# A change to a kernel

A Trainium2 kernel in raw Bass. Each change is traced through the code before it is run; then its result is given, and at the end why.

## The inputs

From the reference program:

~~~python
D_MODEL = 1024
BATCH = 1
SEQ = 1024
DEPTH = 1
CHUNK = 64
D_MIX = D_MODEL
D_CONV = D_MIX // 2
CONV_GROUPS = 8
CONV_WIDTH = 31
HEAD_DIM = 64
N_HEADS = (D_MIX - D_CONV) // HEAD_DIM
N_KV = 2
GROUP = N_HEADS // N_KV
WINDOW = 128
WINDOW_CHUNKS = WINDOW // CHUNK
IN_COLS = 2 * D_CONV + N_HEADS * HEAD_DIM + 2 * N_KV * HEAD_DIM
N_EXPERTS = 32
TOP_K = 4
D_FF = D_MODEL
SWIGLU_LIMIT = 7.0
SWIGLU_ALPHA = 1.702
EXPERT_BLOCK = 128
EPS = 1e-5
kernel_name = "hybrid_conformer_swa_sink_moe_block"
_drawn_inputs = setup_inputs
def setup_inputs(seed: int = 0) -> dict:
    key = jax.random.key(seed)
    ks = jax.random.split(key, 20)
    f32 = jnp.float32
    nrm = lambda k, shape, s: jax.random.normal(k, shape, f32) * s
    return {
        "x": nrm(ks[0], (BATCH, SEQ, D_MODEL), 1.0),
        "norm1_g": 1.0 + nrm(ks[1], (D_MODEL,), 0.02),
        "w_in": nrm(ks[2], (D_MODEL, IN_COLS), D_MODEL ** -0.5),
        "conv_w": nrm(ks[3], (CONV_WIDTH, D_CONV), CONV_WIDTH ** -0.5),
        "conv_b": nrm(ks[4], (D_CONV,), 0.02),
        "conv_ln_g": 1.0 + nrm(ks[5], (D_CONV,), 0.02),
        "conv_ln_b": nrm(ks[6], (D_CONV,), 0.02),
        "q_norm_g": 1.0 + nrm(ks[7], (HEAD_DIM,), 0.02),
        "k_norm_g": 1.0 + nrm(ks[8], (HEAD_DIM,), 0.02),
        "sinks": nrm(ks[9], (N_HEADS,), 1.0),
        "w_out": nrm(ks[10], (D_MIX, D_MODEL), D_MIX ** -0.5),
        "norm2_g": 1.0 + nrm(ks[11], (D_MODEL,), 0.02),
        "router_w": nrm(ks[12], (D_MODEL, N_EXPERTS), D_MODEL ** -0.5),
        "router_b": nrm(ks[13], (N_EXPERTS,), 0.01),
        "w1": nrm(ks[14], (N_EXPERTS, D_MODEL, 2 * D_FF), D_MODEL ** -0.5),
        "b1": nrm(ks[15], (N_EXPERTS, 2 * D_FF), 0.02),
        "w2": nrm(ks[16], (N_EXPERTS, D_FF, D_MODEL), D_FF ** -0.5),
        "b2": nrm(ks[17], (N_EXPERTS, D_MODEL), 0.02),
    }
def setup_inputs(seed=0):
    import zlib
    import numpy as np
    out = dict(_drawn_inputs(seed))
    spreads = {}
    factors = {'q_norm_g': 6.055, 'k_norm_g': 3.577, 'sinks': 4.121, 'b1': 5.498, 'b2': 6.289}
    for name, (base, spread) in spreads.items():
        noise = np.random.default_rng([zlib.crc32(name.encode()), seed]).standard_normal(out[name].shape)
        drawn = base * np.exp(spread * noise) if base else spread * noise
        out[name] = __import__('jax').numpy.asarray(drawn.astype(out[name].dtype))
    for name, factor in factors.items():
        out[name] = (out[name] * factor).astype(out[name].dtype)
    return out
~~~

## The kernel

This version passes the check below. Parts that the changes do not touch are left out, as marked.

~~~python
from contextlib import ExitStack
import numpy as np
import concourse.bass as bass
from concourse import mybir
P = 128
SEQ, D = 1024, 1024
NT = SEQ // P
KD = D // P
D_CONV, WIDTH = 512, 31
CT = D_CONV // P
PAD = WIDTH - 1
HD, NH, NKV = 64, 8, 2
GROUP = NH // NKV
QKV = NH * HD + 2 * NKV * HD
CHUNK = 64
WIN = 3 * CHUNK
NE, TOPK, FF = 32, 4, 1024
MT = FF // P
SLOTS = 256
WIDTHS = [128, 136, 144, 152, 160, 176, 192, 256]
TQ = 64
QMAX = NE + SEQ * TOPK // SLOTS
# ... lines 23 to 25 left out
HALF = 512
def hybrid_block(nc, x, norm1_g, w_in, conv_w, conv_b, conv_ln_g, conv_ln_b, q_norm_g, k_norm_g, sinks,
# ... lines 28 to 33 left out
    rows_d = nc.dram_tensor("token_rows", [SEQ, ROW], f32, kind="Internal").ap()
    with ExitStack() as ctx:
# ... lines 36 to 38 left out
        def sem(name):
            return ctx.enter_context(nc.semaphore(name))
        KW = 256
        arena = sb("arena", [P, 184 * KW + 192])
        def part(kib, *shape):
            at = int(kib * KW)
            n = int(np.prod(shape))
            flat = arena[:, at:at + n]
            if len(shape) == 1:
                return flat
            if len(shape) == 2:
                return flat.rearrange("p (a b) -> p a b", a=shape[0])
            return flat.rearrange("p (a b c) -> p a b c", a=shape[0], b=shape[1])
        w1_sb = part(0, KD, 2 * FF)
        w2_sb = part(64, MT, D)
        xT = part(96, KD, SLOTS)
        act = part(104, MT, SLOTS)
        yT = part(112, KD, SLOTS)
# ... lines 57 to 68 left out
        S = part(9.5, NH, WIN)
        prob = part(15.5, NH, SLOTS)
        PTc = part(23.5, NH, P)
        PTp = part(27.5, NH, CHUNK)
        mask_first = part(29.5, WIN)
        mask_rest = part(30.25, WIN)
        w_qkv = part(32, KD, QKV)
        sigb = part(56, 2, HALF)
        valb = part(60, 2, HALF)
        w_cv = part(64, KD, 2 * D_CONV)
        w_o = part(64, KD, D)
        uT = part(96, KD, SEQ)
        hb = part(96, 4, D)
        vrow = part(112, 2, ROW)
        zT = part(128, CT, PAD + SEQ)
        sqT = part(128, CT, SEQ)
# ... lines 85 to 91 stand in the diff
        xin = part(144.5, NT, D)
        kT = part(176.5, CHUNK + SEQ)
        vv = part(176.5 + 4.25, NT, P)
        rows30 = part(56, P)
        rows_cw = part(56.5, D_CONV)
        rows_b1 = part(13.5, 4, P)
        b2_sb = part(140, D)[0:NE, :]
        rln = part(96, 2, HALF)
        ident = sb("ident", [P, P])
# ... lines 101 to 109 left out
        cols = sb("cols", [P, 32 + CT * WIDTH])
        b1T = sb("b1T", [P, NE * 2 * MT])
        rw = sb("rw", [P, KD, NE])
        sink = sb("sink", [P, NH])
# ... lines 114 to 117 left out
        mx = sb("mx", [P, NH])
        nmx = sb("nmx", [P, NH])
        sd = sb("sd", [P, NH])
        es = sb("es", [P, NH])
        den = sb("den", [P, NH])
        rden = sb("rden", [P, NH])
# ... lines 124 to 153 left out
        gate_cur = sb("gate_cur", [P, 2])
        b1c = sb("b1c", [P, 2 * MT])
        G1, G2, CB, LG, LB, QG, KG, CW = 0, 8, 16, 20, 24, 28, 29, 32
        def col(c):
            return cols[:, c:c + 1]
# ... lines 159 to 165 stand in the diff
        cols_mm, cols_done, b1_mm, b1_done = sem("cols_mm"), sem("cols_done"), sem("b1_mm"), sem("b1_done")
        xsq, xss, xrs, u_ready = sem("xsq"), sem("xss"), sem("xrs"), sem("u_ready")
        ut_mm, ut_act, ut_dve = sem("ut_mm"), sem("ut_act"), sem("ut_dve")
        glu_mm, glu_ev, z_ready = sem("glu_mm"), sem("glu_ev"), sem("z_ready")
        q_mm, kv_mm, q_ev, kv_ev = sem("q_mm"), sem("kv_mm"), sem("q_ev"), sem("kv_ev")
        hss, hrs, qn_ready = sem("hss"), sem("hrs"), sem("qn_ready")
        qt_mm, qt_ev, s_mm, s_ev = sem("qt_mm"), sem("qt_ev"), sem("s_mm"), sem("s_ev")
        m_ready, e_ready, p_ready = sem("m_ready"), sem("e_ready"), sem("p_ready")
# ... lines 174 to 181 stand in the diff
        gt_mm, gt_ev, b2_mm, h2_ready = sem("gt_mm"), sem("gt_ev"), sem("b2_mm"), sem("h2_ready")
        row_out = [sem(f"row_out{i}") for i in range(2)]
        h_out = [sem(f"h_out{i}") for i in range(4)]
        rank_mm, diag_ready, tab_mm, tab_ready = (sem(n) for n in ("rank_mm", "diag_ready", "tab_mm", "tab_ready"))
        w1_in = [sem(f"w1_in{c}") for c in range(2)]
        w2_in = [sem(f"w2_in{c}") for c in range(2)]
        oh_ready, idx_mm, idx_ready, gath_in = sem("oh_ready"), sem("idx_mm"), sem("idx_ready"), sem("gath_in")
        xt_mm, xt_ev, cur_ready = sem("xt_mm"), sem("xt_ev"), sem("cur_ready")
        hid_mm, hid_free, g1_ready, sg_ready, sg_free, act_ready = (sem(n) for n in (
            "hid_mm", "hid_free", "g1_ready", "sg_ready", "sg_free", "act_ready"))
        y_mm, yT_ev, yt_mm, yt_ev = sem("y_mm"), sem("yT_ev"), sem("yt_mm"), sem("yt_ev")
        added = [sem(f"added{i}") for i in range(2)]
        pool_past = sem("pool_past")
# ... lines 195 to 200 stand in the diff
            sp.dma_start(rows_d[t * P:(t + 1) * P, :], vrow[:, t % 2, :]).then_inc(row_out[t % 2], 16)
            sp.wait_ge(h2_ready, t + 1)
            sp.dma_start(out2[t * P:(t + 1) * P, :], hb[:, t % 4, :]).then_inc(h_out[t % 4], 16)
        def expert(w, e):
            return w[e] if isinstance(e, int) else w[ds(e, 1), :, :].rearrange("e a b -> (e a) b")
        def load_w1(sp, c, e):
            src = expert(w1, e)
            for side in range(2):
                lo = side * FF + c * HALF
                sp.dma_start(w1_sb[:, :, lo:lo + HALF],
                             src[:, lo:lo + HALF].rearrange("(k p) n -> p k n", p=P)).then_inc(w1_in[c], 16)
        def load_w2(sp, c, e):
            src = expert(w2, e)
            sp.dma_start(w2_sb[:, :, c * HALF:(c + 1) * HALF],
                         src[:, c * HALF:(c + 1) * HALF].rearrange("(k p) n -> p k n", p=P)).then_inc(w2_in[c], 16)
        @block.sync
        def _(sp):
            for t in range(NT):
                sp.dma_start(xin[:, t, :], x2[t * P:(t + 1) * P, :]).then_inc(x_in[t], 16)
            sp.wait_ge(rows_in, 16 * N_ROWS)
            for h in range(2):
                sp.dma_start(w_cv[:, 4 * h:4 * h + 4, :],
# ... lines 223 to 229 stand in the diff
                sp.dma_start(w_o[g * HD:(g + 1) * HD, CT:KD, :],
                             w_out[lo:lo + GROUP * HD, :].rearrange("(j p) n -> p j n", p=HD)).then_inc(wo_in, 16)
            sp.wait_ge(pt_ev, 3 * NT)
            sp.wait_ge(o_mm, NT)
            sp.wait_ge(z_ready, 2 * CT)
            for c in range(2):
                load_w1(sp, c, 0)
            sp.wait_ge(var_mm, 2)
            sp.dma_start(b2_sb, b2).then_inc(b2_in, 16)
            for t in range(NT):
                if t >= 2:
                    sp.wait_ge(h_ready, t - 1)
                sp.dma_start(xh[:, t % 2, :], x2[t * P:(t + 1) * P, :]).then_inc(xh_in[t % 2], 16)
                if t >= 2:
                    store_rows(sp, t - 2)
            for t in range(NT - 2, NT):
                store_rows(sp, t)
            sp.wait_ge(wo_mm, 2 * NT)
            sp.wait_ge(gath_in, 32)
            for c in range(2):
                load_w2(sp, c, 0)
            sp.wait_ge(tab_ready, 1)
            n_pass = sp.value_load(tabI[0:1, 4 * TQ:4 * TQ + 1], min_val=NE, max_val=QMAX)
            with sp.Fori(1, n_pass) as q:
                e = sp.value_load(tabI[0:1, ds(q, 1)], min_val=0, max_val=NE - 1)
                for c in range(2):
                    sp.wait_ge(hid_mm, q * MT + (4 * c + 4 - MT))
                    load_w1(sp, c, e)
                for c in range(2):
                    sp.wait_ge(y_mm, q * KD + (4 * c + 4 - KD))
                    load_w2(sp, c, e)
# ... lines 261 to 274 left out
        def _(pool):
            own = [0]
            def link(ins):
                own[0] += 1
                ins.then_inc(pool_own, 1)
                pool.wait_ge(pool_own, own[0])
            def rsqrt_mean(dst, src, n, done):
                w = src.shape[-1]
                link(pool.tensor_scalar(src, src, 1.0 / n, EPS, ALU.mult, ALU.add))
                pool.tensor_tensor(dst, src, mhalf[:, 0:w], ALU.pow).then_inc(done, 1)
            link(pool.memset(ident[:], 0.0))
            link(pool.affine_select(out=ident[:], in_=ident[:], compare_op=ALU.not_equal, fill=1.0, base=0,
# ... lines 287 to 289 left out
            link(pool.memset(zT[:, :, 0:PAD], 0.0))
# ... lines 291 to 294 left out
            link(pool.memset(ones_ln[:], 1.0 / D_CONV))
# ... lines 296 to 298 left out
            link(pool.memset(kT[:, 0:CHUNK], 0.0))
            link(pool.memset(prob, 0.0))
            link(pool.memset(mask_rest, 0.0))
            for lo, base, step in ((0, 2 * CHUNK - 1, -1), (CHUNK, -CHUNK, 1)):
                link(pool.affine_select(out=mask_rest[lo:lo + CHUNK, :], in_=mask_rest[lo:lo + CHUNK, :],
                                        compare_op=ALU.is_ge, fill=NEG, base=base, pattern=[[step, WIN]],
                                        channel_multiplier=0))
            link(pool.affine_select(out=mask_first, in_=mask_rest, compare_op=ALU.is_ge, fill=NEG, base=-CHUNK,
                                    pattern=[[1, WIN]], channel_multiplier=0))
            for dst, pattern, cm in ((iota_s[:], [[1, SLOTS]], 0), (iota_e[:], [[1, NE]], 0),
# ... lines 309 to 311 left out
                link(pool.iota(dst, pattern=pattern, base=0, channel_multiplier=cm,
                               allow_small_or_imprecise_dtypes=True))
            for i, n in enumerate(WIDTHS[:-1]):
                pool.memset(limits[:, i:i + 1], float(n))
            link(pool.iota(first_rows[:], pattern=[[2, 2]], base=0, channel_multiplier=1))
            pool.sem_inc(consts, 1)
            def glu(i):
                pool.wait_ge(glu_ev, 2 * (i + 1))
# ... lines 320 to 332 stand in the diff
            for i in range(2):
                pool.wait_ge(row_out[i], 16 * (NT // 2))
            gather(pool, 1)
            for i in range(4):
                pool.wait_ge(h_out[i], 16 * (NT // 4))
# ... lines 338 to 360 left out
        def act_pass(a, q, over):
            q8 = a.snap(q * 8)
            q2 = a.snap(q * 2)
            for m in range(MT):
                a.wait_ge(g1_ready, q8 + m + 1)
                a.wait_ge(sg_free, q8 + m + 1)
                a.activation(sg[:, m % 2, :], g1[:, m % 2, :], ACT.Sigmoid, scale=ALPHA).then_inc(sg_ready, 1)
            def take_yT(d):
                a.wait_ge(y_mm, q8 + d + 1)
                a.activation(yT[:, d, :], bank[2 + d % 2][:, 0:SLOTS], ACT.Copy).then_inc(yT_ev, 1)
            def take_y(b):
# ... lines 372 to 376 left out
                lo = b * HALF
                a.activation(ytok[:, 0, lo:lo + HALF], bank[4 + b][:], ACT.Copy, scale=gate_cur[:, 0:1])
                a.activation(ytok[:, 1, lo:lo + HALF], bank[7][:], ACT.Copy, scale=gate_cur[:, 1:2]
                             ).then_inc(yt_ev, 1)
            def take_rows(b):
                a.wait_ge(yt_mm, q2 + b + 1)
                a.sem_inc(y_mm, KD // 2)
# ... lines 384 to 387 left out
                a.activation(ytok[:, 0, b * HALF:(b + 1) * HALF], bank[4 + b][:], ACT.Copy,
                             scale=gate_cur[:, 0:1]).then_inc(yt_ev, 1)
                a.sem_inc(yT_ev, KD // 2)
# ... lines 391 to 401 left out
        def _(a):
            own = [0]
            def link(ins):
                own[0] += 1
                ins.then_inc(act_own, 1)
                a.wait_ge(act_own, own[0])
            def rows(v, n):
                return v.rearrange("(r c) -> r c", r=n)
            as_rows = [(rows30[0:8, :], rows(norm1_g, 8)), (rows30[8:16, :], rows(norm2_g, 8)),
# ... lines 411 to 414 left out
                       (rows_cw[0:WIDTH, :], conv_w)]
            small = [(rows_b1, b1.rearrange("e (m c) -> (e m) c", c=P).rearrange("(g r) c -> r g c", r=P)),
                     (rw[:], router_w.rearrange("(k p) e -> p k e", p=P)),
                     (sink[:], rows(sinks, 1).to_broadcast([P, NH])),
                     (rb[:], rows(router_b, 1).to_broadcast([P, NE]))]
            assert len(as_rows) == N_ROWS and len(small) == N_SMALL
            for dst, src in as_rows:
                a.dma_start(dst, src).then_inc(rows_in, 16)
# ... lines 423 to 427 left out
            for dst, src in small:
                a.dma_start(dst, src).then_inc(small_in, 16)
            a.wait_ge(cols_done, 1)
            for g in range(0, 2 * KD, 2):
                h, k = divmod(g, KD)
# ... lines 433 to 449 stand in the diff
                a.activation(sq[:, 0:HALF], bank[4][:], ACT.Square).then_inc(q_ev, 1)
            def take_kv(s):
                a.wait_ge(kv_mm, s + 1)
                if s >= 1:
                    a.wait_ge(qn_ready, s)
                a.activation(qs[:, HALF:HALF + P], bank[5][:, 0:P], ACT.Copy)
                a.activation(sq[:, HALF:HALF + P], bank[5][:, 0:P], ACT.Square)
                a.activation(vv[:, s, :], bank[5][:, P:2 * P], ACT.Copy).then_inc(kv_ev, 1)
            def take_qT(s):
                a.wait_ge(qt_mm, s + 1)
                a.activation(qT, bank[6][:].rearrange("p (j q) -> p j q", j=GROUP), ACT.Copy, scale=col(QG))
                a.activation(kT[:, CHUNK + s * P:CHUNK + (s + 1) * P], bank[7][:, 0:P], ACT.Copy, scale=col(KG)
                             ).then_inc(qt_ev, 1)
            def exps(s):
                a.wait_ge(m_ready, s + 1)
# ... lines 465 to 470 stand in the diff
                    a.activation(PTc[:, g * GROUP:(g + 1) * GROUP, :],
                                 bank[g][:].rearrange("p (j q) -> p j q", j=GROUP), ACT.Copy).then_inc(pt_ev, 1)
                a.wait_ge(pt_mm, 3 * s + 3)
                a.activation(PTp, bank[2][:].rearrange("p (j q) -> p j q", j=NH), ACT.Copy).then_inc(pt_ev, 1)
            def take_o(s):
# ... lines 476 to 494 stand in the diff
                h, c = divmod(i, CT)
                a.wait_ge(cen_done, i + 1)
                a.activation(sqT[:, c, h * HALF:(h + 1) * HALF], cT[:, c, h * HALF:(h + 1) * HALF], ACT.Square
                             ).then_inc(csq_done, 1)
            for h in range(2):
                a.wait_ge(lvar, h + 1)
                a.activation(rln[:, h, :], rln[:, h, :], ACT.Sqrt).then_inc(lrs, 1)
# ... lines 502 to 512 stand in the diff
                    a.wait_ge(h_sq, t)
                a.activation(hsq, hb[:, t % 4, :], ACT.Square, accum_out=ss[:, 2, t:t + 1]
                             ).then_inc(h_sq, 1)
            def take_vT(t):
                if t >= 1:
                    a.wait_ge(lg_mm, t)
                for b in range(2):
                    a.wait_ge(vt_mm, 2 * t + b + 1)
                    a.activation(vT[:, 4 * b:4 * b + 4, :], bank[4 + b][:].rearrange("p (k q) -> p k q", k=4),
                                 ACT.Copy).then_inc(vt_ev, 1)
            def gate_exp(t):
                a.wait_ge(lg_neg, t + 1)
                a.activation(eg[:], lg[:], ACT.Exp, bias=gs[:, 0:1]).then_inc(eg_ready, 1)
            def take_GT(t):
                a.wait_ge(gt_mm, t + 1)
                a.activation(GT[:], bank[7][0:NE, 0:P], ACT.Copy).then_inc(gt_ev, 1)
# ... lines 529 to 540 left out
            for i in range(4):
                a.wait_ge(xt_mm, i + 1)
                for k in (2 * i, 2 * i + 1):
                    last = a.activation(xT[:, k, :], bank[6][:, (k % 2) * SLOTS:(k % 2 + 1) * SLOTS], ACT.Copy,
                                        scale=col(G2 + k))
# ... lines 546 to 553 left out
        def dve_pass(v, q, e, e_next, prep, one_hots, take_idx, take_xT):
# ... lines 555 to 557 left out
            def link(ins):
                own[0] += 1
                ins.then_inc(dve_loop, 1)
                v.wait_ge(dve_loop, q32 + own[0])
# ... lines 562 to 571 left out
            def hidden_b(m):
# ... lines 573 to 575 left out
                v.tensor_tensor(tt[:, r, :], g1[:, r, :], sg[:, r, :], ALU.mult).then_inc(dve_loop, 1)
                v.wait_ge(dve_loop, q32 + own[0])
                v.sem_inc(sg_free, 1)
                v.scalar_tensor_tensor(act[:, m, :], l1[:, r, :], 1.0 - LIMIT, tt[:, r, :], ALU.max, ALU.mult
# ... lines 580 to 605 left out
        def _(v):
            own = [0]
            def link(ins):
                own[0] += 1
                ins.then_inc(dve_own, 1)
                v.wait_ge(dve_own, own[0])
            for t in range(NT):
                v.wait_ge(xrs, t + 1)
                v.tensor_scalar(xin[:, t, :], xin[:, t, :], rs[:, 0, t:t + 1], None, ALU.mult).then_inc(u_ready, 1)
                if t == 0:
                    v.wait_ge(cols_mm, 1)
                    v.tensor_copy(cols[:, 0:30], bank[4][:, 0:30])
                    v.tensor_copy(cols[:, CW:CW + CT * WIDTH], bank[4][:, CW:CW + CT * WIDTH]).then_inc(cols_done, 1)
            v.wait_ge(cols_done, 1)
            for g in range(1, 2 * KD, 2):
                h, k = divmod(g, KD)
                v.wait_ge(ut_mm, g + 1)
                v.tensor_scalar(uT[:, k, h * HALF:(h + 1) * HALF], bank[7][:], col(G1 + k), None, ALU.mult
                                ).then_inc(ut_dve, 1)
            v.wait_ge(b1_mm, 1)
            link(v.tensor_copy(b1T[:], bank[5][:]))
            b1v = b1T[:].rearrange("p (e s) -> p e s", e=NE)
            v.tensor_scalar_add(b1v[:, :, MT:], b1v[:, :, MT:], 1.0)
# ... lines 629 to 644 stand in the diff
                                ).then_inc(hss, 1)
                some_taps(1)
                v.wait_ge(hrs, s + 1)
                if s >= 1:
                    v.wait_ge(qt_mm, s)
                r = rs[:, 1, 0:10]
                v.tensor_tensor(qn[:, 0:GROUP], qs[:, 0:HALF].rearrange("p (g j d) -> p j g d", g=NKV, j=GROUP),
                                r[:, 0:NH].rearrange("p (g j) -> p j g", g=NKV).unsqueeze(3)
                                .to_broadcast([P, GROUP, NKV, HD]), ALU.mult)
                v.tensor_tensor(qn[:, GROUP], qs[:, HALF:HALF + P].rearrange("p (g d) -> p g d", g=NKV),
                                r[:, NH:10].unsqueeze(2).to_broadcast([P, NKV, HD]), ALU.mult).then_inc(qn_ready, 1)
            def softmax_a(s):
                m = (mask_first if s == 0 else mask_rest).unsqueeze(1).to_broadcast([P, 2, WIN])
                if s >= 1:
                    v.wait_ge(p_ready, s)
                for b in range(4):
                    v.wait_ge(s_mm, 4 * s + b + 1)
                    ins = v.scalar_tensor_tensor(S[:, 2 * b:2 * b + 2, :],
                                                 bank[b][:, 0:2 * WIN].rearrange("p (h w) -> p h w", h=2),
                                                 HD ** -0.5, m, ALU.mult, ALU.add)
                    ins.then_inc(s_ev, 1)
                v.wait_ge(s_ev, 4 * s + 4)
                link(v.tensor_reduce(mx[:], S, AX.X, ALU.max))
                link(v.tensor_tensor(mx[:], mx[:], sink[:], ALU.max))
                v.tensor_scalar_mul(nmx[:], mx[:], -1.0)
                v.tensor_tensor(sd[:], sink[:], mx[:], ALU.subtract).then_inc(m_ready, 1)
# ... lines 671 to 694 stand in the diff
                t_ = cT[:, c, h * HALF:(h + 1) * HALF]
                v.tensor_tensor(t_, t_, bank[6 + h][:], ALU.subtract).then_inc(cen_done, 1)
            for h in range(2):
                v.wait_ge(var_mm, h + 1)
                v.tensor_scalar_add(rln[:, h, :], bank[6 + h][:], EPS).then_inc(lvar, 1)
            for i in range(2 * CT):
                h, c = divmod(i, CT)
                if c == 0:
                    v.wait_ge(lrs, h + 1)
# ... lines 704 to 714 stand in the diff
                    v.wait_ge(h_out[t % 4], 16 * (t // 4))
                for b in range(2):
                    v.wait_ge(wo_mm, 2 * t + b + 1)
                    last = v.tensor_tensor(hb[:, t % 4, b * HALF:(b + 1) * HALF], bank[mixed_bank(t) + b][:],
                                           xh[:, t % 2, b * HALF:(b + 1) * HALF], ALU.add)
                last.then_inc(h_ready, 1)
            def norm_v(t):
# ... lines 722 to 724 left out
                v.tensor_scalar(vrow[:, t % 2, 0:D], hb[:, t % 4, :], rs[:, 2, t:t + 1], None, ALU.mult
                                ).then_inc(v_ready, 1)
            def route(t):
# ... lines 728 to 734 left out
                for k in range(1, TOPK):
                    dst = Mf[:, t, :] if k == TOPK - 1 else mk[:, k % 2, :]
                    link(v.scalar_tensor_tensor(dst, iota_e[:], ixf[:, k:k + 1], mk[:, (k - 1) % 2, :],
# ... lines 738 to 740 left out
                link(v.tensor_tensor(gg[:], eg[:], Mf[:, t, :], ALU.mult))
                link(v.tensor_reduce(gs[:, 1:2], gg[:], AX.X, ALU.add))
                link(v.reciprocal(gs[:, 2:3], gs[:, 1:2]))
                v.tensor_scalar(vrow[:, t % 2, D:ROW], gg[:], gs[:, 2:3], None, ALU.mult).then_inc(gate_ready, 1)
            def add_b2(t):
                v.wait_ge(b2_mm, t + 1)
                for b in range(2):
                    t_ = hb[:, t % 4, b * HALF:(b + 1) * HALF]
                    last = v.tensor_tensor(t_, t_, bank[4 + b][:], ALU.add)
# ... lines 750 to 761 left out
            link(v.tensor_tensor(rka[:], tokid[:].unsqueeze(2).to_broadcast([P, NT, NE]), pos[:], ALU.subtract))
            link(v.tensor_tensor(rka[:], rka[:], nE[:].unsqueeze(1).to_broadcast([P, NT, NE]), ALU.add))
            link(v.tensor_tensor(rkd[:], pos[:], rka[:], ALU.subtract))
            link(v.tensor_tensor(rkd[:], rkd[:], Mf[:], ALU.mult))
# ... lines 766 to 774 left out
            def take_idx():
                halves = idf[:].rearrange("p (h c) -> p c h", c=2)
                return v.tensor_copy(idf[:], bank[6][:, 0:4]), lambda: v.scalar_tensor_tensor(
                    idx_next[:], halves[:, 0], float(P), halves[:, 1], ALU.mult, ALU.add)
# ... lines 779 to 793 left out
            link(v.tensor_tensor(tb[:, 1, :], tb[:, 0, :], last_pass, ALU.mult))
# ... lines 795 to 813 left out
            v.tensor_scalar(diag[:, 0:TQ], of_pass, t1(TIER), None, ALU.mult).then_inc(diag_ready, 1)
# ... lines 815 to 857 left out
        def pe_pass(pe, q, n, halves, slots_to_tokens, trans_x):
            mm = pe.matmul
# ... lines 860 to 862 left out
            for m in range(MT):
# ... lines 864 to 866 left out
                for side in range(2):
                    lo = side * FF + m * P
# ... lines 869 to 875 left out
            def down(d, ms):
# ... lines 877 to 880 left out
                for m in ms:
                    if d == 0 or (d == 1 and m == MT - 1):
                        pe.wait_ge(act_ready, q8 + m + 1)
                    last = mm(bank[2 + d % 2][:, 0:n],
# ... lines 885 to 888 left out
            def trans_y(d):
# ... lines 890 to 895 left out
                pe.transpose(bank[4 + d // 4][:, c:c + P], yT[:, d, 0:P], ident[:])
                last = pe.transpose(bank[7][:, c:c + P], yT[:, d, P:], ident[:])
                if d % 4 == 3:
                    last.then_inc(yt_mm, 1)
            def down_rows(b, ms):
# ... lines 901 to 903 left out
                for m in ms:
                    if b == 0:
                        pe.wait_ge(act_ready, q8 + m + 1)
                    last = mm(bank[4 + b][:], act[:, m, 0:P], w2_sb[:, m, b * HALF:(b + 1) * HALF],
# ... lines 908 to 910 left out
            if n == P:
# ... lines 912 to 914 left out
                trans_x(q4, 0, halves)
                down_rows(0, range(4, 7))
                trans_x(q4, 1, halves)
                down_rows(0, [7])
                down_rows(1, range(2))
                trans_x(q4, 2, halves)
                down_rows(1, range(2, 4))
                trans_x(q4, 3, halves)
# ... lines 923 to 949 left out
        def _(pe):
            mm = pe.matmul
            pe.wait_ge(ident_ready, 1)
            pe.wait_ge(rows_in, 16 * N_ROWS)
            pe.transpose(bank[4][:, 0:30], rows30[0:30, :], ident[0:30, 0:30])
            for c in range(CT):
                last = pe.transpose(bank[4][:, CW + c * WIDTH:CW + (c + 1) * WIDTH], rows_cw[0:WIDTH, c * P:(c + 1) * P],
                                    ident[0:WIDTH, 0:WIDTH])
            last.then_inc(cols_mm, 1)
            for g in range(2 * KD):
                h, k = divmod(g, KD)
                if k == 0:
                    pe.wait_ge(u_ready, 4 * (h + 1))
                if g >= 2:
                    pe.wait_ge(ut_act if g % 2 == 0 else ut_dve, g // 2)
                for t in range(4):
                    last = pe.transpose(bank[6 + g % 2][:, t * P:(t + 1) * P], xin[:, 4 * h + t, k * P:(k + 1) * P],
# ... lines 967 to 1001 stand in the diff
                    pe.wait_ge(b1_done, 1)
                else:
                    pe.wait_ge(kv_ev, s)
                for k in range(KD):
                    last = mm(bank[5][:, 0:2 * P], uT[:, k, s * P:(s + 1) * P], w_qkv[:, k, HALF:QKV], start=k == 0,
                              stop=k == KD - 1)
                last.then_inc(kv_mm, 1)
            def trans_q(s):
                pe.wait_ge(qn_ready, s + 1)
                if s >= 1:
                    pe.wait_ge(qt_ev, s)
# ... lines 1013 to 1023 stand in the diff
                    if s >= 1 and b == 3:
                        pe.wait_ge(o_ev, s)
                    for h in (2 * b, 2 * b + 1):
                        g, j = divmod(h, GROUP)
                        last = mm(bank[b][:, (h % 2) * WIN:(h % 2 + 1) * WIN], qT[g * HD:(g + 1) * HD, j, :],
                                  kT[g * HD:(g + 1) * HD, s * P:s * P + WIN], start=True, stop=True)
                    last.then_inc(s_mm, 1)
            def trans_p(s):
                pe.wait_ge(p_ready, s + 1)
                for g in range(NKV):
# ... lines 1034 to 1039 stand in the diff
                last.then_inc(pt_mm, 1)
            def weigh_v(s):
                pe.wait_ge(pt_ev, 3 * s + 3)
                for g in range(NKV):
                    o = bank[3][g * HD:(g + 1) * HD, :]
                    last = mm(o, vv[:, s, g * HD:(g + 1) * HD], PTc[:, g * GROUP:(g + 1) * GROUP, :],
                              start=True, stop=s == 0)
                    if s >= 1:
                        last = mm(o.rearrange("p (j q) -> p j q", j=GROUP)[:, :, 0:CHUNK],
# ... lines 1049 to 1051 left out
            def out_half(t, part_):
# ... lines 1053 to 1063 left out
                for b in range(2):
                    for i in range(CT):
                        src = (aT if part_ == 0 else cT)[:, i, t * P:(t + 1) * P]
                        k = i + (CT if part_ == 0 else 0)
                        last = mm(bank[mixed_bank(t) + b][:], src, w_o[:, k, b * HALF:(b + 1) * HALF],
                                  start=part_ == 0 and i == 0, stop=part_ == 1 and i == CT - 1)
                    if part_ == 1:
                        last.then_inc(wo_mm, 1)
            proj_kv(0)
            proj_q(0)
            for s in ATTN:
# ... lines 1075 to 1088 stand in the diff
            def channel_sum(src, ready, done):
                for h in range(2):
                    ready(h)
                    for c in range(CT):
                        last = mm(bank[6 + h][:], ones_ln[:], src[:, c, h * HALF:(h + 1) * HALF], start=c == 0,
                                  stop=c == CT - 1)
# ... lines 1095 to 1097 left out
            channel_sum(cT, lambda h: pe.wait_ge(qt_ev, NT), mean_mm)
            trans_p(NT - 1)
            weigh_v(NT - 1)
            channel_sum(sqT, lambda h: pe.wait_ge(csq_done, CT * (h + 1)), var_mm)
            out_half(1, 0)
            out_half(2, 0)
            def trans_gates(u):
                pe.wait_ge(gate_ready, u + 1)
                pe.wait_ge(lvar, 2)
                pe.transpose(bank[7][0:NE, 0:P], vrow[:, u % 2, D:ROW], ident[:]).then_inc(gt_mm, 1)
            def gates_b2(u):
# ... lines 1109 to 1114 left out
                for b in range(2):
                    last = mm(bank[4 + b][:], GT[:], b2_sb[:, b * HALF:(b + 1) * HALF], start=True, stop=True)
                last.then_inc(b2_mm, 1)
            for t in range(NT + 1):
# ... lines 1119 to 1121 left out
                if 1 <= t <= NT:
# ... lines 1123 to 1128 left out
                    for b in range(2):
                        if u >= 1:
                            pe.wait_ge(vt_ev, 2 * u)
                        for k in range(4):
                            c = 4 * b + k
                            last = pe.transpose(bank[4 + b][:, k * P:(k + 1) * P],
                                                vrow[:, u % 2, c * P:(c + 1) * P], ident[:])
                        last.then_inc(vt_mm, 1)
                if t < NT:
                    if t == 0:
                        pe.wait_ge(mix_ready, CT)
                    if t == NT // 2:
                        pe.wait_ge(mix_ready, 2 * CT)
# ... lines 1142 to 1144 left out
                if 1 <= t <= NT:
                    u = t - 1
                    pe.wait_ge(vt_ev, 2 * u + 2)
                    if u == 0:
                        pe.wait_ge(lvar, 2)
                    else:
                        pe.wait_ge(lg_neg, u)
                    for k in range(KD):
                        last = mm(bank[6][:, 0:NE], vT[:, k, :], rw[:, k, :], start=k == 0, stop=k == KD - 1)
# ... lines 1154 to 1158 left out
            for t in range(NT + 1):
                for u in range(min(t, NT - 1) + 1):
                    own_tile = u == t
                    last = mm(bank[0][:, t * NE:(t + 1) * NE], tri_b[:] if own_tile else ones_b[:], Mb[:, u, :],
                              start=u == 0, stop=u == min(t, NT - 1))
            last.then_inc(rank_mm, 1)
            def slots_to_tokens(n):
                pe.wait_ge(oh_ready, n)
                for h in range(2):
                    for t in range(NT):
                        last = mm(bank[6][:, 2 * h:2 * h + 2], onehot[:, t, h * P:(h + 1) * P], tokcode[:, t, :],
# ... lines 1170 to 1183 left out
            mm(bank[1][:, 0:TQ], ones_f[:], diag[:, 0:TQ], start=True, stop=True).then_inc(tab_mm, 1)
# ... lines 1185 to 1188 left out
            mm(bank[1][:, 0:5 * TQ + 4], ones_f[:], diag[:], start=True, stop=True).then_inc(tab_mm, 1)
# ... lines 1190 to 1228 left out
~~~

## The check

Each version is built for the chip and then run in the instruction-level simulator with its race detector on. The run must end, and the outputs must be finite and agree with the reference within bounds. A version can fail by a data race, a semaphore race, a deadlock, NaN or inf, wrong values, a read of memory that it has not written, or a refusal by the build. The simulator fills memory that was never written with NaN and refuses most reads of bytes that still belong to an earlier tile. The race detector takes semaphore waits and drains, with what follows from them, as order. Queue order serves between TensorE's matmuls and transposes, except in the row-tile case below; on another engine it does not order a compute instruction's write after an earlier compute instruction's read, whatever the distance. It also counts as data races, when nothing orders them, two engines on one PSUM bank and 32-partition quadrant, reads included; two matmuls from different row tiles of one tiling mode into one bank and quadrant; and two Pool instructions in which different Q7 cores both read or both write the same 16 partitions, the cores being counted from each operand's start partition. A wait on an engine's compute instruction covers its earlier compute instructions. Most reads of SBUF or PSUM bytes last written under another tensor's name are refused, padding included.

## Change 1, to the kernel above

~~~diff
--- before.py
+++ after.py
@@ -85,7 +85,6 @@
         xh = part(128, 2, D)
         vT = part(136, KD, P)
         sqx = part(24, D)
-        sigl = part(121, 2, HALF)
         hsq = part(121, D)
         cT = part(144.5, CT, SEQ)
         aT = part(160.5, CT, SEQ)
@@ -159,7 +158,7 @@
         bank = [ctx.enter_context(nc.psum_tensor(f"bank{b}", [P, HALF], f32)) for b in range(8)]
         x_in = [sem(f"x_in{t}") for t in range(NT)]
         wcv_in, wqkv_in, wo_in = sem("wcv_in"), sem("wqkv_in"), sem("wo_in")
-        first_tap = sem("first_tap")
+        first_tap, gate_mm, val_mm, rden_ready = (sem(n) for n in ("first_tap", "gate_mm", "val_mm", "rden_ready"))
         rows_in, small_in = sem("rows_in"), sem("small_in")
         xh_in = [sem(f"xh_in{i}") for i in range(2)]
         b2_in, ident_ready, consts = sem("b2_in"), sem("ident_ready"), sem("consts")
@@ -174,8 +173,7 @@
         pt_mm, pt_ev, o_mm, o_ev = sem("pt_mm"), sem("pt_ev"), sem("o_mm"), sem("o_ev")
         conv_done, mean_mm, cen_done, csq_done, var_mm = (sem(n) for n in (
             "conv_done", "mean_mm", "cen_done", "csq_done", "var_mm"))
-        lvar, lrs, cn_done, sil_act, mix_ready = (sem(n) for n in (
-            "lvar", "lrs", "cn_done", "sil_act", "mix_ready"))
+        lvar, lrs, cn_done, mix_ready = (sem(n) for n in ("lvar", "lrs", "cn_done", "mix_ready"))
         wo_mm, h_ready, h_sq, h_rs, v_ready = (sem(n) for n in ("wo_mm", "h_ready", "h_sq", "h_rs", "v_ready"))
         vt_mm, vt_ev, lg_mm, lg_neg, eg_ready, gate_ready, mask_ready = (sem(n) for n in (
             "vt_mm", "vt_ev", "lg_mm", "lg_neg", "eg_ready", "gate_ready", "mask_ready"))
@@ -195,6 +193,9 @@
         dve_own, act_own, pool_own, dve_loop = sem("dve_own"), sem("act_own"), sem("pool_own"), sem("dve_loop")
         N_ROWS, N_SMALL = 10, 4
         ATTN = range(NT)
+        EARLY, UNITS = 2, 2 * CT
+        def unit_of(s):
+            return EARLY + s if EARLY + s < UNITS else None
         block = ctx.enter_context(nc.Block())
         def store_rows(sp, t):
             sp.wait_ge(gate_ready, t + 1)
@@ -223,7 +224,7 @@
                              w_in[512 * h:512 * h + 512, 0:2 * D_CONV].rearrange("(k p) n -> p k n", p=P)
                              ).then_inc(wcv_in, 16)
             sp.dma_start(w_qkv, w_in[:, 2 * D_CONV:].rearrange("(k p) n -> p k n", p=P)).then_inc(wqkv_in, 16)
-            sp.wait_ge(glu_mm, 2 * CT)
+            sp.wait_ge(val_mm, UNITS - EARLY)
             sp.dma_start(w_o[:, 0:CT, :], w_out[0:D_CONV, :].rearrange("(k p) n -> p k n", p=P)).then_inc(wo_in, 16)
             for g in range(NKV):
                 lo = D_CONV + g * GROUP * HD
@@ -320,13 +321,19 @@
                 c, h = divmod(i, 2)
                 pool.tensor_tensor(zT[:, c, PAD + h * HALF:PAD + (h + 1) * HALF], sigb[:, i % 2, :],
                                    valb[:, i % 2, :], ALU.mult).then_inc(z_ready, 1)
-            for i in range(2 * CT):
-                glu(i)
-            for s in range(NT):
+            def qk_rsqrt(s):
                 pool.wait_ge(hss, s + 1)
                 if s >= 1:
                     pool.wait_ge(qn_ready, s)
                 rsqrt_mean(rs[:, 1, 0:10], ss[:, 1, 0:10], HD, hrs)
+            for i in range(EARLY):
+                glu(i)
+            qk_rsqrt(0)
+            for s in ATTN:
+                if s + 1 < NT:
+                    qk_rsqrt(s + 1)
+                if unit_of(s) is not None:
+                    glu(unit_of(s))
             for t in range(NT):
                 pool.wait_ge(h_sq, t + 1)
                 rsqrt_mean(rs[:, 2, t:t + 1], ss[:, 2, t:t + 1], D, h_rs)
@@ -433,17 +440,21 @@
                 a.wait_ge(ut_mm, g + 1)
                 a.activation(uT[:, k, h * HALF:(h + 1) * HALF], bank[6][:], ACT.Copy, scale=col(G1 + k)
                              ).then_inc(ut_act, 1)
-            for i in range(2 * CT):
-                a.wait_ge(glu_mm, i + 1)
+            def take_gate(i, src):
                 if i >= 2:
                     a.wait_ge(z_ready, i - 1)
-                a.activation(sigb[:, i % 2, :], bank[2 * (i % 2) + 1][:], ACT.Sigmoid).then_inc(glu_ev, 1)
-                a.activation(valb[:, i % 2, :], bank[2 * (i % 2)][:], ACT.Copy).then_inc(glu_ev, 1)
-                if i % 2 == 1:
-                    c = i // 2
-                    a.wait_ge(z_ready, i + 1)
-                    a.activation(cT[:, c, :], zT[:, c, 0:SEQ], ACT.Identity, scale=col(CW + c * WIDTH), bias=col(CB + c)
-                                 ).then_inc(first_tap, 1)
+                a.activation(sigb[:, i % 2, :], src[:], ACT.Sigmoid).then_inc(glu_ev, 1)
+            def take_val(i, src):
+                a.activation(valb[:, i % 2, :], src[:], ACT.Copy).then_inc(glu_ev, 1)
+            def tap_zero(i):
+                c, h = divmod(i, 2)
+                a.wait_ge(z_ready, i + 1)
+                a.activation(cT[:, c, h * HALF:(h + 1) * HALF], zT[:, c, h * HALF:(h + 1) * HALF], ACT.Identity,
+                             scale=col(CW + c * WIDTH), bias=col(CB + c)).then_inc(first_tap, 1)
+            for i in range(EARLY):
+                a.wait_ge(glu_mm, i + 1)
+                take_gate(i, bank[2 * i + 1])
+                take_val(i, bank[2 * i])
             def take_q(s):
                 a.wait_ge(q_mm, s + 1)
                 a.activation(qs[:, 0:HALF], bank[4][:], ACT.Copy)
@@ -465,6 +476,13 @@
                 for h in range(NH):
                     a.activation(S[:, h, :], S[:, h, :], ACT.Exp, bias=nmx[:, h:h + 1], accum_out=den[:, h:h + 1])
                 a.activation(es[:], sd[:], ACT.Exp).then_inc(e_ready, 1)
+            def normalize(s):
+                a.wait_ge(rden_ready, s + 1)
+                if s >= 1:
+                    a.wait_ge(pt_mm, 3 * s)
+                for h in range(NH):
+                    last = a.activation(prob[:, h, CHUNK:], S[:, h, :], ACT.Copy, scale=rden[:, h:h + 1])
+                last.then_inc(p_ready, 1)
             def take_PT(s):
                 for g in range(NKV):
                     a.wait_ge(pt_mm, 3 * s + g + 1)
@@ -476,19 +494,33 @@
                 a.wait_ge(o_mm, s + 1)
                 a.activation(aT[:, :, s * P:(s + 1) * P], bank[3][:].rearrange("p (j q) -> p j q", j=GROUP), ACT.Copy
                              ).then_inc(o_ev, 1)
+            tap_zero(0)
             take_kv(0)
+            tap_zero(1)
             take_q(0)
             for s in ATTN:
                 if s + 1 < NT:
                     take_kv(s + 1)
                 take_qT(s)
                 if s >= 1:
-                    take_PT(s - 1)
+                    if unit_of(s - 1) is not None:
+                        tap_zero(unit_of(s - 1))
+                    exps(s - 1)
+                    normalize(s - 1)
+                if unit_of(s) is not None:
+                    a.wait_ge(gate_mm, s + 1)
+                    take_gate(unit_of(s), bank[2])
                 if s + 1 < NT:
                     take_q(s + 1)
                 if s >= 1:
+                    take_PT(s - 1)
+                if unit_of(s) is not None:
+                    a.wait_ge(val_mm, s + 1)
+                    take_val(unit_of(s), bank[7])
+                if s >= 1:
                     take_o(s - 1)
-                exps(s)
+            exps(NT - 1)
+            normalize(NT - 1)
             take_PT(NT - 1)
             take_o(NT - 1)
             for i in range(2 * CT):
@@ -502,11 +534,8 @@
             for i in range(2 * CT):
                 h, c = divmod(i, CT)
                 a.wait_ge(cn_done, i + 1)
-                if i >= 2:
-                    a.wait_ge(mix_ready, i - 1)
                 src = cT[:, c, h * HALF:(h + 1) * HALF]
-                a.activation(sigl[:, i % 2, :], src, ACT.Sigmoid, bias=col(LB + c), scale=col(LG + c))
-                a.activation(src, src, ACT.Identity, bias=col(LB + c), scale=col(LG + c)).then_inc(sil_act, 1)
+                a.activation(src, src, ACT.Silu, bias=col(LB + c), scale=col(LG + c)).then_inc(mix_ready, 1)
             def h_square(t):
                 a.wait_ge(h_ready, t + 1)
                 if t >= 1:
@@ -629,16 +658,23 @@
             for k in range(KD):
                 last = v.tensor_scalar(rw[:, k, :], rw[:, k, :], col(G2 + k), None, ALU.mult)
             last.then_inc(b1_done, 1)
-            taps = [(c, j) for c in range(CT) for j in range(1, WIDTH)]
-            def tap(c, j):
-                if j == 1:
-                    v.wait_ge(first_tap, c + 1)
-                link(v.scalar_tensor_tensor(cT[:, c, :], zT[:, c, j:j + SEQ], col(CW + c * WIDTH + j), cT[:, c, :],
+            SPLIT = 10
+            taps = [(0, 0, 2, j) for j in range(1, WIDTH)]
+            for c in range(1, CT):
+                taps += [(c, 0, 1, j) for j in range(1, 1 + SPLIT)]
+                taps += [(c, 0, 2, j) for j in range(1 + SPLIT, WIDTH)]
+                taps += [(c, 1, 2, j) for j in range(1, 1 + SPLIT)]
+            def tap(c, lo, hi, j):
+                v.wait_ge(first_tap, 2 * c + hi)
+                lo, n = lo * HALF, (hi - lo) * HALF
+                out_ = cT[:, c, lo:lo + n]
+                link(v.scalar_tensor_tensor(out_, zT[:, c, lo + j:lo + j + n], col(CW + c * WIDTH + j), out_,
                                             ALU.mult, ALU.add))
             def some_taps(n):
-                for c, j in taps[:n]:
-                    tap(c, j)
-                del taps[:n]
+                halves = 0
+                while taps and halves < 2 * n:
+                    halves += taps[0][2] - taps[0][1]
+                    tap(*taps.pop(0))
             def norm_qk(s):
                 v.wait_ge(q_ev, s + 1)
                 v.tensor_reduce(ss[:, 1, 0:10], sq.rearrange("p (h d) -> p h d", d=HD), AX.X, ALU.add
@@ -671,24 +707,23 @@
             def softmax_b(s):
                 v.wait_ge(e_ready, s + 1)
                 link(v.tensor_tensor(den[:], den[:], es[:], ALU.add))
-                link(v.reciprocal(rden[:], den[:]))
-                if s >= 1:
-                    v.wait_ge(pt_mm, 3 * s)
-                v.tensor_tensor(prob[:, :, CHUNK:], S, rden[:].unsqueeze(2).to_broadcast([P, NH, WIN]), ALU.mult
-                                ).then_inc(p_ready, 1)
-            some_taps(2 * (WIDTH - 1) + 9)
+                v.reciprocal(rden[:], den[:]).then_inc(rden_ready, 1)
+            some_taps(5)
             norm_qk(0)
             for s in ATTN:
-                some_taps(1)
+                long = unit_of(s) is not None
+                some_taps(4 if long else 3)
+                if s >= 1:
+                    softmax_b(s - 1)
                 if s + 1 < NT:
+                    some_taps(7 if long else 3)
                     norm_qk(s + 1)
-                if s + 1 == NT:
+                    some_taps(4 if long else 2)
+                else:
                     some_taps(len(taps))
                     v.sem_inc(conv_done, 1)
                 softmax_a(s)
-                some_taps(2)
-                softmax_b(s)
-                some_taps(2)
+            softmax_b(NT - 1)
             for i in range(2 * CT):
                 h, c = divmod(i, CT)
                 v.wait_ge(mean_mm, h + 1)
@@ -704,11 +739,7 @@
                     link(v.reciprocal(rln[:, h, :], rln[:, h, :]))
                 t_ = cT[:, c, h * HALF:(h + 1) * HALF]
                 v.tensor_tensor(t_, t_, rln[:, h, :], ALU.mult).then_inc(cn_done, 1)
-            for i in range(2 * CT):
-                h, c = divmod(i, CT)
-                v.wait_ge(sil_act, i + 1)
-                t_ = cT[:, c, h * HALF:(h + 1) * HALF]
-                v.tensor_tensor(t_, t_, sigl[:, i % 2, :], ALU.mult).then_inc(mix_ready, 1)
+            v.wait_ge(cn_done, 2 * CT)
             def residual(t):
                 v.wait_ge(xh_in[t % 2], 16 * (t // 2 + 1))
                 if t >= 4:
@@ -967,35 +998,40 @@
                                         ident[:])
                 last.then_inc(ut_mm, 1)
             pe.wait_ge(wcv_in, 32)
-            for i in range(2 * CT):
+            def gated(i, side, dst):
                 c, h = divmod(i, 2)
-                if i < 2:
-                    pe.wait_ge(ut_act, KD // 2 * (h + 1))
-                    pe.wait_ge(ut_dve, KD // 2 * (h + 1))
-                if i >= 2:
-                    pe.wait_ge(glu_ev, 2 * (i - 1))
-                for side in range(2):
-                    for k in range(KD):
-                        lo = side * D_CONV + c * P
-                        last = mm(bank[2 * (i % 2) + side][:], w_cv[:, k, lo:lo + P], uT[:, k, h * HALF:(h + 1) * HALF],
-                                  start=k == 0, stop=k == KD - 1)
-                last.then_inc(glu_mm, 1)
-                if i == 1:
-                    pe.wait_ge(small_in, 16 * N_SMALL)
-                    for g in range(4):
-                        last = pe.transpose(bank[5][:, g * P:(g + 1) * P], rows_b1[:, g, :], ident[:])
-                    last.then_inc(b1_mm, 1)
-            def proj_q(s, ks=range(KD)):
+                lo = side * D_CONV + c * P
+                for k in range(KD):
+                    last = mm(dst[:], w_cv[:, k, lo:lo + P], uT[:, k, h * HALF:(h + 1) * HALF],
+                              start=k == 0, stop=k == KD - 1)
+                return last
+            for i in range(EARLY):
+                pe.wait_ge(ut_act, KD // 2 * (i + 1))
+                pe.wait_ge(ut_dve, KD // 2 * (i + 1))
+                gated(i, 1, bank[2 * i + 1])
+                gated(i, 0, bank[2 * i]).then_inc(glu_mm, 1)
+            pe.wait_ge(small_in, 16 * N_SMALL)
+            for g in range(4):
+                last = pe.transpose(bank[5][:, g * P:(g + 1) * P], rows_b1[:, g, :], ident[:])
+            last.then_inc(b1_mm, 1)
+            def gate_unit(s):
+                pe.wait_ge(glu_ev, 2 * unit_of(s))
+                if s >= 1:
+                    pe.wait_ge(s_ev, 4 * (s - 1) + 3)
+                gated(unit_of(s), 1, bank[2]).then_inc(gate_mm, 1)
+            def val_unit(s):
+                pe.wait_ge(qt_ev, s + 1)
+                gated(unit_of(s), 0, bank[7]).then_inc(val_mm, 1)
+            def proj_q(s):
                 if s == 0:
                     pe.wait_ge(wqkv_in, 16)
                     pe.wait_ge(cols_done, 1)
                 else:
                     pe.wait_ge(q_ev, s)
-                for k in ks:
+                for k in range(KD):
                     last = mm(bank[4][:], uT[:, k, s * P:(s + 1) * P], w_qkv[:, k, 0:HALF], start=k == 0,
                               stop=k == KD - 1)
-                if KD - 1 in ks:
-                    last.then_inc(q_mm, 1)
+                last.then_inc(q_mm, 1)
             def proj_kv(s):
                 if s == 0:
                     pe.wait_ge(wqkv_in, 16)
@@ -1013,11 +1049,13 @@
                 flat = qn.rearrange("p j g d -> p j (g d)")
                 for j in range(GROUP):
                     pe.transpose(bank[6][:, j * P:(j + 1) * P], flat[:, j, :], ident[:])
+                if s >= 1 and unit_of(s - 1) is not None:
+                    pe.wait_ge(glu_ev, 2 * unit_of(s - 1) + 2)
                 pe.transpose(bank[7][:, 0:P], flat[:, GROUP, :], ident[:]).then_inc(qt_mm, 1)
             def scores(s):
                 pe.wait_ge(qt_ev, s + 1)
                 if s == 0:
-                    pe.wait_ge(glu_ev, 4 * CT)
+                    pe.wait_ge(glu_ev, 2 * EARLY + 1)
                 for b in range(4):
                     if s >= 1 and b < 3:
                         pe.wait_ge(pt_ev, 3 * (s - 1) + b + 1)
@@ -1034,6 +1072,8 @@
                     for j in range(GROUP):
                         last = pe.transpose(bank[g][:, j * P:(j + 1) * P], prob[:, g * GROUP + j, P:2 * P], ident[:])
                     last.then_inc(pt_mm, 1)
+                if s + 1 < NT and unit_of(s + 1) is not None:
+                    pe.wait_ge(glu_ev, 2 * unit_of(s + 1) + 1)
                 for h in range(NH):
                     last = pe.transpose(bank[2][:, h * CHUNK:(h + 1) * CHUNK], prob[0:CHUNK, h, 0:P],
                                         ident[0:CHUNK, 0:CHUNK])
@@ -1075,14 +1115,16 @@
                 if s + 1 < NT:
                     proj_kv(s + 1)
                 trans_q(s)
+                if unit_of(s) is not None:
+                    gate_unit(s)
                 if s + 1 < NT:
-                    proj_q(s + 1, range(KD - 2))
+                    proj_q(s + 1)
                 if s == NT - 1:
                     out_half(0, 0)
                 if s >= 1:
                     trans_p(s - 1)
-                if s + 1 < NT:
-                    proj_q(s + 1, [KD - 2, KD - 1])
+                if unit_of(s) is not None:
+                    val_unit(s)
                 if s >= 1:
                     weigh_v(s - 1)
                 scores(s)
~~~

### Trace

1. The diff, in order.
   - `sigl` (121 KiB) is dropped. Semaphores `gate_mm`, `val_mm` and `rden_ready` are added, and `sil_act` goes.
   - `EARLY=2`, `UNITS=8`, and `unit_of(s)=2+s` for s=0..5.
   - SP: the `w_o` load waits on `val_mm` 6.
   - Pool: `qk_rsqrt` and `glu` interleave.
   - ACT: the GLU splits into `take_gate` (bank 2) and `take_val` (bank 7), `tap_zero` works per half, `normalize` is new, the loop is reordered, and Silu works in place.
   - DVE: some taps of c>=1 become half-width, `softmax_b` moves one trip later, and the mix multiply becomes `v.wait_ge(cn_done, 2 * CT)`.
   - PE: `gated`, `gate_unit` and `val_unit` are added, with waits in `trans_q`, `scores` and `trans_p`.

2. Early units. Unit 0 uses banks 1 and 0, unit 1 banks 3 and 2. Unit 1 waits for `ut_act` and `ut_dve` 8, so banks 6 and 7 are drained before `trans_q(0)`. The b1 transposes go to bank 5, and `proj_kv(0)` waits on `b1_done`.

3. Is bank 2 free for `gate_unit(s)`? At s=0, `glu_ev>=4` covers ACT's read of unit 1's value. At s=3, `s_ev>=4*2+3=11` is the third DVE read of scores(2), which is bank 2; `scores(2)` itself waited for the PTp copy. After the gate, `trans_p(s-1)` writes bank 2 behind `glu_ev>=2*unit_of(s)+1`. At s=3 (unit 5) that is 11: ten increments for units 0..4 plus this gate. `scores(0)` has no `trans_p` before it and waits for 5, unit 2's gate. These waits also separate the 64-row and 128-row matmuls on the bank.

4. Bank 7. `val_unit(s)` waits `qt_ev>=s+1`, after ACT's kT read. `trans_q(s)` waits `glu_ev>=2*unit_of(s-1)+2`, the value copy. At s=6 that is 16, the final total. At s=7 no unit intervened since. `channel_sum` reaches banks 6 and 7 behind `qt_ev` 8.

5. Slots of `sigb` and `valb`. `take_gate(i)` waits `z_ready>=i-1`, so `glu(i-2)` has finished with slot i%2; `take_val(i)` follows that wait. `glu(i)` needs `glu_ev` 2(i+1), both halves of unit i.

6. First taps. `tap_zero(i)` waits `z_ready>=i+1`. Half 0 reads zT columns 0..511, half 1 reads 512..1023, all within Pool's finished units (half 0 ends at 541). `first_tap>=2c+1` means half 0 of c is seeded, 2c+2 means both. A half-0 tap with j=10 reads up to 521, clear of the concurrent Pool write at 542. A half-1 tap with j=10 reads to 1033, below 1054. For c>=1, half 0 gets j 1..10 and 11..30, and half 1 gets 11..30 and 1..10, so each tap occurs once per half. `hi` is used in the wait before `lo` is rebound. The write of cT over `xin` follows PE's transposes through `glu_mm`.

7. Can DVE's taps deadlock? In trip s, ACT seeds unit s+1 before `exps(s-1)`, so `first_tap` can reach s+2. Measured in full taps, DVE has done 5 before the loop and 20 after s=0, all in c=0 (needs 2). Trip 1 reaches 35: six full c=0 taps and two halves in the 7-call, then eight halves; it needs 3 and has 3. Trip 2 runs 35..50 and needs 4, has 4. Trip 3 reaches 65, needs 5. Trip 4 reaches 80, needs 6. Trip 5 reaches 95, needs 7. Trip 6 is the short one, to 103, needs 8, which ACT's trip 6 supplies from unit 7. Trip 7 drains the list. No parity overshoot occurs.

8. Does that seed itself depend on the waiting DVE work? For trip 2, `tap_zero(3)` needs `z_ready` 4 from Pool's trip 1, behind `qk_rsqrt(2)`. That needs `hss` 3, made in DVE's trip 1. Before it, ACT needs `kv_mm` 4 and `qt_mm` 3, hence `qn_ready` 3, also from DVE trip 1. `scores(1)` needs `pt_ev` and `o_ev` from ACT trip 1. The chain closes on past trips.

9. Other cycles. In trip s, ACT runs exps(s-1), normalize(s-1), the gate, take_q, take_PT, take_val, take_o. PE runs gate_unit, proj_q, trans_p, val_unit, weigh_v, scores. `trans_p` waits for `p_ready` and the gate copy, both earlier on ACT than take_PT. `val_unit` waits only on `qt_ev`. `exps(s-1)` needs `m_ready` s from DVE's previous trip, and `normalize` needs `softmax_b(s-1)`, placed before the 7-call. DVE's `softmax_a(s)` waits `p_ready` s. No loop forms.

10. Softmax buffers. `normalize` reads S after its own ACT writes through `e_ready`, DVE, `rden_ready`. DVE rewrites S behind `p_ready`. `rden` is rewritten after `e_ready` s+1, an ACT instruction later than normalize(s-1). `den` and `es` are rewritten by ACT only after `rden_ready` of the prior tile; `nmx` and `sd` after `e_ready`. prob's rewrite waits `pt_mm>=3s`, all three increments of the prior tile. Its left 64 columns come from Pool's linked memset, which precedes `z_ready` and thus ACT.

11. Projection and attention copies. `take_kv(s+1)` waits `qn_ready` s+1, protecting qs and sq. ACT's qT rewrite follows `qt_mm`, which is later on PE than the previous scores. PTc's rewrite follows a `pt_mm` later than the previous `weigh_v`; the Trainium skill's tensor engine page states that matmuls complete in program order.

12. Pool's `qk_rsqrt` still waits on `hss` and `qn_ready`, so `ss` and `rs` are guarded whichever `glu` lies between. All operands start at partition 0.

13. Loads. `w_cv` is last read by value unit 7, the sixth `val_mm`; gates precede it on PE. `w_o` may then overwrite 64..96 KiB. `load_w1` waits for `pt_ev` 24, `o_mm` 8 and `z_ready` 8; normalize's S reads lie behind `p_ready` and hence `pt_ev`.

14. What went with the removed mix loop? `hb` (96 KiB) overlies `rln`, which DVE's last multiplies read. The new `cn_done` 8 wait completes those reads before `residual` writes hb. Silu reads and writes cT after `cn_done` i+1, and PE waits `mix_ready` 4 and 8, now ACT's increments. Its value x'·sigmoid(x') equals the old product. `hsq` no longer shares with sigl. The Trainium skill's ScalarE page names Silu as an activation; whether the simulator evaluates it is not shown. The waits at the head of `out_half`, with the banks for `out_half(0, 0)`, are left out; the call keeps its place between `proj_q` and `trans_p`.

15. No fault is found. The riskiest new access is the gate matmul in bank 2, between scores(s-1) and `trans_p(s-1)`. It is closed by `pe.wait_ge(s_ev, 4 * (s - 1) + 3)` before and `pe.wait_ge(glu_ev, 2 * unit_of(s + 1) + 1)` after. The forecast is a pass, with Silu support the remaining doubt.

Verdict before the run: it passes the check (chance of passing: 84 in 100).

### Result

The version deadlocked.

~~~text
DeadlockException: Deadlock detected!
simulate(): machine quiescent with 18 timeline(s) still parked — deadlock:
  core 0 I-1543: parked on SemWait { wait: SyncWait { sync_type: semaphore, id: 111, ant_name: Some("first_tap"), wait_mode: sem_ge_imm, wait_value: Some(6), wait_reg: None }, receive_overhead_ns: 7 }
  core 0 I-3036: parked on SemWait { wait: SyncWait { sync_type: semaphore, id: 142, ant_name: Some("qn_ready"), wait_mode: sem_ge_imm, wait_value: Some(5), wait_reg: None }, receive_overhead_ns: 12 }
  core 0 I-327: parked on SemWait { wait: SyncWait { sync_type: semaphore, id: 140, ant_name: Some("hss"), wait_mode: sem_ge_imm, wait_value: Some(6), wait_reg: None }, receive_overhead_ns: 8 }
  core 0 I-65: parked on SemWait { wait: SyncWait { sync_type: semaphore, id: 113, ant_name: Some("val_mm"), wait_mode: sem_ge_imm, wait_value: Some(6), wait_reg: None }, receive_overhead_ns: 0 }
  core 0 I-702: parked on SemWait { wait: SyncWait { sync_type: semaphore, id: 142, ant_name: Some("qn_ready"), wait_mode: sem_ge_imm, wait_value: Some(5), wait_reg: None }, receive_overhead_ns: 8 }
[cut]
~~~

## Trying a fix

The first line of the message is a vector instruction parked on first_tap at 6; I-3036 and I-702 wait for qn_ready 5, I-327 for hss 6, and I-65, the `w_o` load, for val_mm 6. The rest is cut. Step 7 left out the `some_taps(1)` inside `norm_qk`. With it the vector engine does 6 full taps before the loop and 16 per long trip, so trip 3 starts at 54; 4 and 7 make 65, and the tap inside `norm_qk(4)` is the first full tap of c=2, which needs 6. That seed is `tap_zero(5)` in trip 4, behind `take_qT(4)`, hence qn_ready 5, which this same `norm_qk(4)` gives. The added `some_taps(7 if long else 3)` sets it off. Trip 5 has the same slip: its 7-call passes 95 and needs 8 before `norm_qk(6)`. A repair can count the inner tap, before the loop and in each long trip. Smaller calls do this and keep it.

~~~diff
--- before.py
+++ after.py
@@ -709,5 +709,5 @@
                 link(v.tensor_tensor(den[:], den[:], es[:], ALU.add))
                 v.reciprocal(rden[:], den[:]).then_inc(rden_ready, 1)
-            some_taps(5)
+            some_taps(4)
             norm_qk(0)
             for s in ATTN:
@@ -717,5 +717,5 @@
                     softmax_b(s - 1)
                 if s + 1 < NT:
-                    some_taps(7 if long else 3)
+                    some_taps(6 if long else 3)
                     norm_qk(s + 1)
                     some_taps(4 if long else 2)
~~~

Five taps now precede the loop and a long trip does 4+6+1+4=15. Up to `qn_ready` the totals are 31, 46, 61, 76 and 91 in trips 1 to 5, needing first_tap 3, 4, 5, 6 and 7, which the same trips seed. Trips end at 35, 50, 65, 80 and 95, before the next need. Trip 6 needs 8 and has it; trip 7 drains the rest. Silu in the simulator and accesses after the deadlock are untested, so a hidden second fault is the main risk. Chance of passing: 77 in 100.

The patched version passed the check.

The pass agrees with the recount, trip 5 included; the patched version was not run on a chip. The patch cures the fault and adds no wait. Neither hunk was tested alone: by the count the second alone would suffice, and the first alone would still fail in trip 5. It gives up seven full taps of filling before the last trip, which then drains 16 full taps and not 9. By the same count the `some_taps(1)` in `norm_qk` could be dropped instead; that was not run.

## Why change 1 failed

The deciding rule is in the code: `tap` waits `first_tap >= 2 * c + hi`, and `norm_qk` calls `some_taps(1)` between its `hss` and `qn_ready` increments. Any tap run before a trip's `qn_ready` may therefore ask only for seeds that ACT gives by that same trip.

Before the change, ACT gave every `first_tap` in its GLU loop, ahead of `take_kv(0)`, so no seed depended on `norm_qk`.

The semaphore cycle holds on any schedule. The Trainium skill's page on hangs names unsatisfiable waits as a cause of hangs, so a chip would hang too (not run).

The trace in hindsight. Step 7 went wrong at "DVE has done 5 before the loop and 20 after s=0". The kernel listing prints `some_taps(1)` right after `.then_inc(hss, 1)`, outside the hunks of the diff, so reading the diff alone misses it. The true totals are 6 before the loop and 22, 38, 54 and 70 after trips 0 to 3.

The step also compared whole trips. The position relative to `norm_qk(s + 1)` decides, because the next seed on ACT depends on its `qn_ready`. In trip 1 a tap needing 4 comes just after `norm_qk(2)`, and that is harmless. In trip 3 the tap needing 6 falls inside `norm_qk(4)`. In trip 5 the tap needing 8 comes before `norm_qk(6)`. The patched version moves both into the next trips, 4 and 6, after `qn_ready` 5 and 7 have been given.

Step 8 rested on the same count and tested the seed for trip 2 only. Step 9's "No loop forms" does not hold for the version as changed, for the same reason, and neither does step 15's "No fault is found".

To carry over. When filler work that waits on a semaphore is spread through a software pipeline, count every call, those inside helpers included. Then check each point where the awaited value rises against the increment that the producer's next step needs.
